# A change to a kernel

A Trainium2 kernel in Tile. Each change is traced through the code before it is run; then its result is given, and at the end why.

## The inputs

From the reference program:

~~~python
D_MODEL = 1024
BATCH = 1
SEQ = 4096
DEPTH = 1
CHUNK = 64
Q_BLOCK = 128
FOX_HEADS = 8
FOX_HEAD_DIM = 64
FOX_WIDTH = FOX_HEADS * FOX_HEAD_DIM
RET_HEADS = 4
RET_HEAD_DIM = 128
RET_WIDTH = RET_HEADS * RET_HEAD_DIM
D_MIX = FOX_WIDTH + RET_WIDTH
SPLIT_SIZES = [FOX_WIDTH, FOX_WIDTH, FOX_WIDTH, FOX_WIDTH, FOX_HEADS, RET_WIDTH, RET_WIDTH, RET_WIDTH, RET_WIDTH]
D_IN = sum(SPLIT_SIZES)
ROPE_BASE = 10000.0
NORM_EPS = 1e-6
GN_EPS = 1e-5
kernel_name = "hybrid_fox_retention_block"
_drawn_inputs = setup_inputs
def setup_inputs(seed: int = 0) -> dict:
    key = jax.random.key(seed)
    kx, kg1, kin, kfb, kout, kg2 = jax.random.split(key, 6)
    x = jax.random.normal(kx, (BATCH, SEQ, D_MODEL), jnp.float32)
    pre_norm_gain = 1.0 + 0.02 * jax.random.normal(kg1, (DEPTH, D_MODEL), jnp.float32)
    w_in = jax.random.normal(kin, (DEPTH, D_MODEL, D_IN), jnp.float32) * (D_MODEL ** -0.5)
    fox_forget_bias = jnp.linspace(1.0, 6.0, FOX_HEADS, dtype=jnp.float32)[None, :] + 0.01 * jax.random.normal(kfb, (DEPTH, FOX_HEADS), jnp.float32)
    w_out = jax.random.normal(kout, (DEPTH, D_MIX, D_MODEL), jnp.float32) * (D_MIX ** -0.5)
    post_norm_gain = 1.0 + 0.02 * jax.random.normal(kg2, (DEPTH, D_MODEL), jnp.float32)
    return {"x": x, "pre_norm_gain": pre_norm_gain, "w_in": w_in, "fox_forget_bias": fox_forget_bias, "w_out": w_out, "post_norm_gain": post_norm_gain}
def setup_inputs(seed=0):
    import zlib
    import numpy as np
    out = dict(_drawn_inputs(seed))
    spreads = {}
    factors = {}
    for name, (base, spread) in spreads.items():
        noise = np.random.default_rng([zlib.crc32(name.encode()), seed]).standard_normal(out[name].shape)
        drawn = base * np.exp(spread * noise) if base else spread * noise
        out[name] = __import__('jax').numpy.asarray(drawn.astype(out[name].dtype))
    for name, factor in factors.items():
        out[name] = (out[name] * factor).astype(out[name].dtype)
    return out
~~~

## The kernel

This version passes the check below. Parts that the changes do not touch are left out, as marked.

~~~python
import math
from contextlib import ExitStack
import concourse.bass as bass
import concourse.tile as tile
from concourse import mybir
from concourse._compat import with_exitstack
F32 = mybir.dt.float32
F32R = mybir.dt.float32r
F16 = mybir.dt.float16
BF16 = mybir.dt.bfloat16
AF = mybir.ActivationFunctionType
ALU = mybir.AluOpType
AX = mybir.AxisListType
D = 1024
KT = 8
FH = 8
RH = 4
NEG = -1.0e30
NORM_EPS = 1e-6
GN_EPS = 1e-5
# ... lines 21 to 26 stand in the diff
    tc: tile.TileContext,
    x: bass.AP,
    pre_gain: bass.AP,
    w_in: bass.AP,
    fbias: bass.AP,
    w_out: bass.AP,
    post_gain: bass.AP,
    rope: bass.AP,
    cst: bass.AP,
    chunk_decay,
    out: bass.AP,
):
    nc = tc.nc
    S = x.shape[1]
    NT = S // 128
    NB = S // 512
    x2 = x[0]
    w2 = w_in[0]
# ... lines 45 to 51 stand in the diff
    cnt = [0]
    def SB(tag, shape, dt=F32):
        cnt[0] += 1
        return sbp.tile(shape, dt, tag=tag, name=f"{tag}_{cnt[0]}", bufs=BUFS.get(tag, 1))
    def PS(tag):
        cnt[0] += 1
        return psp.tile([128, 512], F32, tag=tag, name=f"{tag}_{cnt[0]}", bufs=BUFS[tag])
    def DR(name, shape, dt=F32):
        return drp.tile(shape, dt, tag=name, name=name)
    def f32(ap):
        return ap.bitcast(F32)
    def mm(o, lhsT, rhs, start, stop):
# ... lines 64 to 82 stand in the diff
        nc.vector.tensor_scalar(out=o, in0=a, scalar1=s1, scalar2=s2, op0=op0, op1=op1)
    def stt(o, a, s, b, op0, op1):
        nc.vector.scalar_tensor_tensor(out=o, in0=a, scalar=s, in1=b, op0=op0, op1=op1)
    XT = DR("XT", [NB, KT, 128, 2, 512])
    QL = [DR(f"QL{h}", [2, 64, S]) for h in range(FH)]
    KL = [DR(f"KL{h}", [2, 64, S]) for h in range(FH)]
    CK = DR("CK", [3, FH, S])
    ZO = DR("ZO", [3, 512])
    VD = [DR(f"VD{g}", [4, 128, NT, 129], F16) for g in range(2)]
    ZD = [DR(f"ZD{g}", [4, 128, NT, 64]) for g in range(2)]
    MX = [DR(f"MX{b}", [KT, 128, 4, 128]) for b in range(NB)]
    NC1 = 256 + RH * 128 + 2 * RH
    csb = SB("csb", [128, NC1])
    tri = csb[:, 0:128]
    idf = csb[:, 128:256]
    dpt = csb[:, 256 : 256 + RH * 128].rearrange("p (h i) -> p h i", h=RH)
    kdec = csb[:, 256 + RH * 128 : 256 + RH * 128 + RH]
    epsp = csb[:, 256 + RH * 128 + RH : NC1]
    idb = SB("idb", [128, 128], BF16)
    maskT = SB("maskT", [128, 128], BF16)
    maskM = SB("maskM", [128, 128], BF16)
    gain = SB("gain", [128, KT])
    fbb = SB("fbb", [128, FH])
    wff = SB("wff", [128, KT, FH])
    nhalf = SB("nhalf", [128, 4])
    onesr = SB("onesr", [1, 128])
    vsc = [SB(f"vsc{g}", [128, 2]) for g in range(2)]
    state = [SB(f"state{h}", [128, 5, 128]) for h in range(2)]
    def setup():
        dma(gain, pre_gain[0].rearrange("(k p) -> p k", p=128))
        dma(csb, cst[:, 0:NC1])
    def setup2():
        dma(wff, w2[:, 2048 : 2048 + FH].rearrange("(k p) e -> p k e", p=128))
        dma(fbb, fbias[0:1, :].to_broadcast([128, FH]))
        nc.vector.memset(nhalf, -0.5)
        nc.vector.memset(onesr, 1.0)
        mk = SB("s2", [128, 2, 128])
        dma(mk, cst[:, NC1 : NC1 + 256].rearrange("p (a i) -> p a i", a=2))
        zo = SB("s2", [3, 512])
        nc.vector.memset(zo, 1.0)
        nc.vector.memset(zo[0:1], 0.0)
        dma(ZO, zo)
        on = SB("s2", [FH, 512])
        nc.vector.memset(on, 1.0)
        for b in range(NB):
            dma(CK[0, :, b * 512 : (b + 1) * 512], on)
        nc.vector.tensor_copy(out=idb, in_=idf)
        nc.vector.tensor_copy(out=maskT, in_=mk[:, 0, :])
        nc.vector.tensor_copy(out=maskM, in_=mk[:, 1, :])
    def w_raw(g, k):
        raw = SB("s4", [128, 4, 256])
        if g < 4:
            base = 0 if g < 2 else 2048 + FH
            src = w2[k * 128 : (k + 1) * 128, base : base + 2048].rearrange("p (s c) -> p s c", s=4)
            dma(raw, src[:, :, (g % 2) * 256 : (g % 2) * 256 + 256])
        else:
            dma(raw, wo2[k * 128 : (k + 1) * 128, :].rearrange("p (s c) -> p s c", s=4))
        return raw
    def w_split(g, k, raw):
        wt = SB("w", [128, 2, 1024 + FH], F32R)
        r = raw.rearrange("p s c -> p (s c)")
        if g == 4:
            nc.scalar.copy(out=wt[:, 0, 0:1024], in_=r)
            tt(wt[:, 1, 0:1024], r, f32(wt[:, 0, 0:1024]), ALU.subtract)
            return wt
        if g == 0:
            parts = [(r[:, 0:768], 0, 768), (wff[:, k, :], 768, 776), (r[:, 768:1024], 776, 1032)]
        else:
            parts = [(r, 0, 1024)]
        gk = gain[:, k : k + 1]
        for src, a, b in parts:
            nc.scalar.activation(out=wt[:, 0, a:b], in_=src, func=AF.Copy, scale=gk)
            stt(wt[:, 1, a:b], src, gk, f32(wt[:, 0, a:b]), ALU.mult, ALU.subtract)
        return wt
    def v_scale(g, W):
        mk = SB("sm", [128, KT])
        for k in range(KT):
            nc.vector.tensor_reduce(out=mk[:, k : k + 1], in_=f32(W[k][:, 0, 512:768]), axis=AX.X, op=ALU.max, apply_absolute_value=True)
        m1 = SB("sm", [128, 1])
        nc.vector.tensor_reduce(out=m1, in_=mk, axis=AX.X, op=ALU.max)
        p = PS("gen")
        nc.tensor.transpose(p[0:1, 0:128], m1, idf)
        m2 = SB("sm", [1, 1])
        nc.vector.tensor_reduce(out=m2, in_=p[0:1, 0:128], axis=AX.X, op=ALU.max)
        ts(m2, m2, 1e-30, 1.0 / 32.0, ALU.max, ALU.mult)
        p2 = PS("gen")
        mm(p2[:, 0:1], onesr, m2, True, True)
        nc.vector.tensor_copy(out=vsc[g][:, 1:2], in_=p2[:, 0:1])
        nc.vector.reciprocal(out=vsc[g][:, 0:1], in_=vsc[g][:, 1:2])
        ts(vsc[g][:, 0:1], vsc[g][:, 0:1], 0.5, None, ALU.mult, ALU.bypass)
    def a_load(b, i):
        xs = []
        for t in (2 * i, 2 * i + 1):
            xt_ = SB("s4", [128, D])
# ... lines 177 to 201 stand in the diff
    def a_k(b, xs, i, k, X):
        if i == 0:
            X.append(SB("xt" if b % 2 == 0 else "kc", [128, 2, 512], F32R))
        o = X[k]
        p = PS("gen")
        for t in range(2):
# ... lines 208 to 216 stand in the diff
        return o
    def unit(outs, lhs, rhss):
        for k in range(KT):
            for i, (pw, px) in enumerate(PASSES):
                for o, r in zip(outs, rhss):
                    mm(o, lhs(k, pw, px), r(k, pw, px), k == 0 and i == 0, k == KT - 1 and i == 2)
            yield k
    def unit_T(W, X, col, p):
        return unit([p], lambda k, pw, px: W[k][:, pw, col : col + 128], [lambda k, pw, px: X[k][:, px, :]])
    def unit_N(W, X, t, cols, ps):
        return unit(
            ps,
            lambda k, pw, px: X[k][:, px, t * 128 : (t + 1) * 128],
# ... lines 230 to 271 stand in the diff
        e = SB("sm", [128, n])
# ... lines 273 to 295 stand in the diff
                nc.vector.tensor_copy(out=c[:, sl], in_=p[0:FH, sl])
# ... lines 297 to 307 stand in the diff
        raws = [w_raw(0, 0)]
# ... lines 309 to 363 stand in the diff
        def __init__(self, g):
            self.g = g
            self.W, self.X, self.raws = [], [], []
            self.done = 0
        def pre(self, k):
            self.raws.append(w_raw(self.g, k))
            if k >= 2:
                self.W.append(w_split(self.g, k - 2, self.raws[k - 2]))
            if self.g < 4:
                self.X.append(xt_load(0, k))
        def finish_pre(self):
            for k in (KT - 2, KT - 1):
                self.W.append(w_split(self.g, k, self.raws[k]))
    f1, r0, r1, og = Group(1), Group(2), Group(3), Group(4)
    nxt_group = {1: r0, 2: r1, 3: og}
    def group_blocks(G):
        X = G.X
        for b in range(NB):
            nX = []
            def hook(k, b=b, nX=nX):
                if b + 1 < NB:
                    nX.append(xt_load(b + 1, k))
                else:
                    nxt_group[G.g].pre(k)
            yield b, X, hook
            G.done = b + 1
            X = nX
    def fill_f1():
        G = f1
        G.finish_pre()
        W = G.W
        yield 10000.0
        v_scale(1, W)
        for b, X, hook in group_blocks(G):
            for j in range(4):
# ... lines 399 to 405 stand in the diff
                for k in unit_N(W, X, t, ((512, 1024),), [p]):
# ... lines 407 to 434 stand in the diff
            psc.rearrange("p (c i) -> p c i", c=4),
# ... lines 436 to 486 stand in the diff
            vt = SB("s4", [128, 4, 256])
            zt = SB("s4", [128, 4, 256])
# ... lines 489 to 502 stand in the diff
                    p = PS("gen")
# ... lines 504 to 520 stand in the diff
    chunk_list = [(h, c) for h in range(FH) for c in range(NB)]
    need_f1 = [lambda n: None]
    def load_chunk(h, c):
        if h >= 4:
            need_f1[0](c + 1)
        kc = SB("kc", [128, 2, 512], F32R)
        sl = slice(c * 512, (c + 1) * 512)
        dma(f32(kc[:, 0, :]), KL[h].rearrange("w p t -> (w p) t")[:, sl])
        dma(f32(kc[0:3, 1, :]), CK[:, h, sl])
        dma(f32(kc[3:67, 1, :]), KL[h][0, :, sl])
        vt = SB("vt", [128, 4, 129], F16)
        dma(vt, VD[h // 4][h % 4, :, 4 * c : 4 * c + 4, :])
        chunks[h, c] = (kc, vt)
    xqs = {}
    lqs = {}
    def load_x(n):
        if n >= len(items):
            return
        h, qb = items[n]
        if h >= 4:
            need_f1[0](qb + 1)
        xq = SB("xq", [128, 512], F32R)
        sl = slice(qb * 512, (qb + 1) * 512)
        dma(f32(xq[0:3, :]), ZO)
        dma(f32(xq[3:67, :]), QL[h][1, :, sl])
        xqs[n] = xq
    def load_lq(n):
        if n >= len(items):
            return
        h, qb = items[n]
        lq = SB("lq", [128, 512], F32R)
        dma(f32(lq), QL[h].rearrange("w p t -> (w p) t")[:, qb * 512 : (qb + 1) * 512])
        z = SB("s2", [128, 4, 64])
        dma(z, ZD[h // 4][h % 4, :, 4 * qb : 4 * qb + 4, :])
        lqs[n] = (lq, z)
    def max_tiles(n):
        if n >= len(items):
            return
        h, qb = items[n]
        xq = xqs[n]
        mrow = SB("mrow", [128, 4, NB])
        for t in range(4):
            for c in range(qb + 1):
                kc, _ = chunks[h, c]
                diag = c == qb
                w = 128 * (t + 1) if diag else 512
                wm = max(w, 256)
                p = PS("mx")
                mm(p[:, 0:wm], xq[0:67, t * 128 : (t + 1) * 128], kc[0:67, 1, 0:wm], True, not diag)
                if diag:
# ... lines 571 to 582 stand in the diff
            pass
    def attention():
        for i in range(min(len(chunk_list), BUFS["kc"])):
            load_chunk(*chunk_list[i])
        cpos = [BUFS["kc"]]
        for n in range(4):
            load_x(n)
        for n in range(2):
# ... lines 591 to 598 stand in the diff
            _, vt = chunks_use[it["n"], kt]
            if first:
                it["acc"] = [PS("pv"), PS("pv")]
            for t in range(max(0, i), 4):
                a = it["acc"][t // 2]
                o = (t % 2) * 256
                sl = slice(t * 128, (t + 1) * 128)
                v = vt[:, kt % 4, :]
                mm(a[:, o : o + 129], ph[:, sl], v, first and t % 2 == 0, False)
                mm(a[:, o : o + 65], pl[:, sl], v[:, 0:65], False, i == t)
            if qb == NB - 1 and kt % 4 == 3 and cpos[0] < len(chunk_list):
                load_chunk(*chunk_list[cpos[0]])
                cpos[0] += 1
            if i == 1 or last:
                b = 0 if i == 1 else 1
                if b == 0:
                    it["ac"] = SB("s2", [128, 4, 129])
                nc.scalar.copy(
                    out=it["ac"][:, 2 * b : 2 * b + 2, :],
# ... lines 618 to 636 stand in the diff
            xq = xqs.pop(n)
# ... lines 638 to 644 stand in the diff
                c, kk = kt // 4, kt % 4
                kc, vt = chunks[h, c]
                chunks_use[n, kt] = (kc, vt)
                i = kt - 4 * qb
                q0 = max(0, i) * 128
                qm = min(q0, 256)
                st = PS("st")
                mm(st[:, qm:512], kc[0:67, 1, kk * 128 : (kk + 1) * 128], xq[0:67, qm:512], True, False)
                mm(st[:, qm:512], kc[:, 0, kk * 128 : (kk + 1) * 128], lq[:, qm:512], False, i < 0)
                if i >= 0:
                    mm(st[:, q0 : q0 + 128], idb, maskT, False, True)
                pf = SB("pf", [128, 512])
                ph = SB("ph", [128, 512], F16)
# ... lines 658 to 664 stand in the diff
                    em += 1
                    next(mg, None)
                if len(pvq) > LAG:
                    emit_pv()
                yield 1000.0 * (512 - q0) / 512
            drain(mg)
            load_x(n + 4)
            load_lq(n + 2)
        while pvq:
            emit_pv()
    def fill_o():
        G = og
        G.finish_pre()
        W = G.W
        gb = SB("s4", [128, D])
        dma(gb, post_gain[0:1, :].to_broadcast([128, D]))
        yield 10000.0
        banks = [0]
        def bank():
            banks[0] += 1
            return PS("gen" if attn_alive[0] else ("gen", "st", "mx")[banks[0] % 3])
        def prep(n):
            b, t = n // 4, n % 4
            mxt = SB("s4", [128, KT, 128])
            dma(mxt, MX[b][:, :, t, :].rearrange("e p d -> p e d"))
            X = []
            yield 0
            for half in range(2):
                p = bank()
                for e in range(4):
                    nc.tensor.transpose(p[:, e * 128 : (e + 1) * 128], mxt[:, half * 4 + e, :], idf)
                o = SB("xt", [128, 2, 512], F32R)
                split_bank(p, o)
# ... lines 698 to 703 stand in the diff
            if n == 0 or (n not in preps):
                preps[n] = None
                while not all((h, b) in attn_done for h in range(FH)):
                    yield -1
                flush()
                yield from prep(n)
            r0_ = n * 128
            xr = SB("s4", [128, D])
            dma(xr, x2[r0_ : r0_ + 128, :])
            y = SB("s4", [128, D])
            ss = SB("sm", [128, 4])
            X = Xs.pop(n)
            nxt = None
            for hf in range(2):
                p = bank()
                if n + 1 < NT and nxt is None and all((h, (n + 1) // 4) in attn_done for h in range(FH)):
                    flush()
                    preps[n + 1] = nxt = prep(n + 1)
                    next(nxt)
                for k in unit(
                    [p],
                    lambda k, pw, px: X[k][:, px, :],
                    [lambda k, pw, px: W[k][:, pw, hf * 512 : (hf + 1) * 512]],
                ):
# ... lines 728 to 743 stand in the diff
    def fillers():
        yield from fill_f1()
        yield from fill_r(r0)
        yield from fill_r(r1)
        yield from fill_o()
    with tc.manual_schedule():
        phase_f0()
        fg = fillers()
        alive = [True]
        def step_fill():
            try:
                tick()
                return next(fg)
            except StopIteration:
                alive[0] = False
                return -1
        def need(n):
            while f1.done < n and alive[0]:
                step_fill()
            flush()
        need_f1[0] = need
        RATIO = 1.18
        credit = 0.0
        for c in attention():
            tick()
            credit = min(credit + c * RATIO, 4000.0)
            while credit > 0 and alive[0]:
                u = step_fill()
                if u < 0:
                    break
                credit -= u
        attn_alive[0] = False
        flush()
        while alive[0]:
            if step_fill() < 0 and alive[0]:
                raise RuntimeError("the filler is blocked")
def _constants(S):
    import numpy as np
    half = 64
    f = np.float32
    inv = (f(1.0) / (f(10000.0) ** (np.arange(half, dtype=f) / f(half)))).astype(f)
    ang = (np.arange(S, dtype=f)[:, None] * inv[None, :]).astype(f)
    cos = np.cos(ang.astype(np.float64)).astype(f).T
    sin = np.sin(ang.astype(np.float64)).astype(f).T
    tab = np.stack([np.concatenate([cos, cos], 0), np.concatenate([-sin, sin], 0)], 0)
    rope = np.ascontiguousarray(tab.reshape(2, 128, S // 512, 512).transpose(2, 1, 0, 3))
    lg = np.log1p(-np.exp(np.linspace(math.log(1.0 / 32), math.log(1.0 / 512), RH)))
    dk = 128.0 ** -0.5
    i = np.arange(128)
    ii, jj = i[None, :], i[:, None]
    tri = (jj <= ii).astype(f)
    mT = np.where(jj > ii, f(NEG), f(0.0)).astype(f)
    parts = [tri, np.eye(128, dtype=f)]
    for h in range(RH):
        same = (ii // 64) == (jj // 64)
# ... lines 799 to 801 left out
        parts.append((d * np.exp(-lg[h] * (ii + 1.0)) * dk).astype(f))
    parts.append(np.stack([np.exp(lg[h] * (127.0 - i)) * dk for h in range(RH)], 1).astype(f))
    parts.append(np.stack([GN_EPS * np.exp(-2.0 * lg[h] * (i + 1.0)) for h in range(RH)], 1).astype(f))
    parts += [mT, np.ascontiguousarray(mT.T)]
    cst = np.ascontiguousarray(np.concatenate(parts, 1))
    return rope, cst, [float(np.exp(lg[h] * 128.0)) for h in range(RH)]
_INS = ["x", "pre_norm_gain", "w_in", "fox_forget_bias", "w_out", "post_norm_gain"]
def kernel(**inputs):
# ... lines 810 to 817 left out
    rope, cst, decay = _constants(shape[1])
    named = [(n, inputs[n]) for n in _INS] + [("rope", rope), ("cst", cst)]
    for name, a in named:
        a = _np.ascontiguousarray(a)
        arrays[f"in_{name}_dram"] = a
        args.append(nc.dram_tensor(f"in_{name}_dram", a.shape, _mybir.dt.from_np(a.dtype), kind="ExternalInput").ap())
# ... lines 824 to 828 left out
~~~

## The check

Each version is built for the chip and then run in the instruction-level simulator with its race detector on. The run must end, and the outputs must be finite and agree with the reference within bounds. A version can fail by a data race, a semaphore race, a deadlock, NaN or inf, wrong values, a read of memory that it has not written, or a refusal by the build. The simulator fills memory that was never written with NaN and refuses most reads of bytes that still belong to an earlier tile. Tile gives a tile its slot at its first write; tiles of one tag take their slots in the order in which the code first writes them, while other ready work may be reordered; a deadlock over slots is found when the kernel is built.

## Change 1, to the kernel above

~~~diff
--- before.py
+++ after.py
@@ -21,6 +21,7 @@
 PSHIFT = 24.0
 PASSES = ((0, 0), (0, 1), (1, 0))
 COST_MM = 216.0
+PLO_POOL = (1,)
 @with_exitstack
 def kernel_body(
     ctx: ExitStack,
@@ -45,7 +46,7 @@
     wo2 = w_out[0]
     out2 = out[0]
     KC = max(8, NB + 1)
-    BUFS = dict(w=8, xt=8, kc=KC, vt=KC, s4=7, xq=4, lq=2, s2=8, pf=2, ph=4, pl=4, sm=16, cc=2, st=2, mx=2, pv=2, gen=2)
+    BUFS = dict(w=8, xt=8, kc=KC, vt=KC, s4=6, xq=4, lq=2, s2=8, pf=3, ph=5, pl=5, sm=16, cc=2, st=2, mx=2, pv=2, gen=2)
     sbp = ctx.enter_context(tc.tile_pool(name="sbp", bufs=1))
     psp = ctx.enter_context(tc.tile_pool(name="psp", bufs=1, space=bass.MemoryType.PSUM))
     drp = ctx.enter_context(tc.tile_pool(name="drp", bufs=1, space=bass.MemoryType.DRAM))
@@ -64,19 +65,17 @@
         nc.tensor.matmul(out=o, lhsT=lhsT, rhs=rhs, start=start, stop=stop, skip_group_check=True)
     def dma(o, i):
         nc.sync.dma_start(out=o, in_=i)
-    waiting = []
-    def later(o, i, n=4):
-        waiting.append([n, o, i])
+    chains = []
+    def spawn(gen):
+        if next(gen, None) is not None:
+            chains.append(gen)
     def tick():
-        for w in waiting:
-            w[0] -= 1
-        while waiting and waiting[0][0] <= 0:
-            _, o, i = waiting.pop(0)
-            dma(o, i)
+        for c in list(chains):
+            if next(c, None) is None:
+                chains.remove(c)
     def flush():
-        while waiting:
-            _, o, i = waiting.pop(0)
-            dma(o, i)
+        while chains:
+            tick()
     def tt(o, a, b, op):
         nc.vector.tensor_tensor(out=o, in0=a, in1=b, op=op)
     def ts(o, a, s1, s2, op0, op1):
@@ -177,25 +176,29 @@
             dma(xt_, x2[b * 512 + t * 128 : b * 512 + (t + 1) * 128, :])
             xs.append(xt_)
         return xs
+    def ptt(o, a, b, op):
+        nc.gpsimd.tensor_tensor(out=o, in0=a, in1=b, op=op)
     def rstd_of(ss, n, scale, eps):
-        v = SB("sm", [128, 4])
-        ts(v[:, 0:n], ss[:, 0:n], scale, eps, ALU.mult, ALU.add)
-        r = SB("sm", [128, 4])
-        nc.gpsimd.tensor_tensor(out=r[:, 0:n], in0=v[:, 0:n], in1=nhalf[:, 0:n], op=ALU.pow)
-        a = SB("sm", [128, 4])
-        tt(a[:, 0:n], r[:, 0:n], r[:, 0:n], ALU.mult)
-        tt(a[:, 0:n], a[:, 0:n], v[:, 0:n], ALU.mult)
-        ts(a[:, 0:n], a[:, 0:n], -0.5, 1.5, ALU.mult, ALU.add)
-        tt(r[:, 0:n], r[:, 0:n], a[:, 0:n], ALU.mult)
+        v, r, a = (SB("sm", [128, 4])[:, 0:n] for _ in range(3))
+        nc.gpsimd.tensor_scalar(out=v, in0=ss[:, 0:n], scalar1=scale, scalar2=eps, op0=ALU.mult, op1=ALU.add)
+        ptt(r, v, nhalf[:, 0:n], ALU.pow)
+        ptt(a, r, r, ALU.mult)
+        ptt(a, a, v, ALU.mult)
+        nc.gpsimd.tensor_scalar(out=a, in0=a, scalar1=-0.5, scalar2=1.5, op0=ALU.mult, op1=ALU.add)
+        ptt(r, r, a, ALU.mult)
         return r
     def a_norm(xs):
         ss = SB("sm", [128, 4])
         for t in range(2):
             junk = SB("s2", [128, D], BF16)
             nc.scalar.activation(out=junk, in_=xs[t], func=AF.Square, accum_out=ss[:, t : t + 1])
+            yield 1
         r = rstd_of(ss, 2, 1.0 / D, NORM_EPS)
+        yield 1
+        yield 1
         for t in range(2):
             ts(xs[t], xs[t], r[:, t : t + 1], None, ALU.mult, ALU.bypass)
+            yield 1
     def split_bank(p, o):
         nc.scalar.copy(out=o[:, 0, :], in_=p)
         tt(o[:, 1, :], p, f32(o[:, 0, :]), ALU.subtract)
@@ -208,9 +211,12 @@
             nc.tensor.transpose(p[:, t * 128 : (t + 1) * 128], xs[t][:, k * 128 : (k + 1) * 128], idf)
         sl = slice(i * 256, i * 256 + 256)
         nc.scalar.copy(out=o[:, 0, sl], in_=p[:, 0:256])
+        yield 1
         tt(o[:, 1, sl], p[:, 0:256], f32(o[:, 0, sl]), ALU.subtract)
         if i == 1:
-            later(XT[b, k], f32(o))
+            for _ in range(3):
+                yield 1
+            dma(XT[b, k], f32(o))
     def xt_load(b, k):
         o = SB("xt", [128, 2, 512], F32R)
         dma(f32(o), XT[b, k])
@@ -230,42 +236,49 @@
             [lambda k, pw, px, c=c: W[k][:, pw, c[0] : c[1]] for c in cols],
         )
     def evac_qk(p, g, b, j):
+        ih = 1 if j < 2 else 0
         if g == 0:
             hi, lo = SB("xq", [128, 512], F32R), SB("lq", [128, 512], F32R)
         else:
             st = SB("s4", [128, 2, 512], F32R)
-            ih = 1 if j < 2 else 0
             hi, lo = st[:, ih, :], st[:, 1 - ih, :]
         nc.scalar.copy(out=hi, in_=p)
+        yield 1
         tt(lo, p, f32(hi), ALU.subtract)
+        for _ in range(3):
+            yield 1
         dst = QL if j < 2 else KL
         sl = slice(b * 512, (b + 1) * 512)
         for a in range(2):
             h = 4 * g + 2 * (j % 2) + a
             ps = slice(a * 64, (a + 1) * 64)
             if g == 0:
-                ih = 1 if j < 2 else 0
-                later(dst[h][ih, :, sl], f32(hi[ps]))
-                later(dst[h][1 - ih, :, sl], f32(lo[ps]))
+                dma(dst[h][ih, :, sl], f32(hi[ps]))
+                dma(dst[h][1 - ih, :, sl], f32(lo[ps]))
             else:
-                later(dst[h][:, :, sl].rearrange("w p t -> p w t"), f32(st[ps]))
+                dma(dst[h][:, :, sl].rearrange("w p t -> p w t"), f32(st[ps]))
     def fox_stage():
         vst = SB("s4", [128, 4, 4, 129], F16)
         nc.gpsimd.memset(vst[:, :, :, 64:65], 1.0)
         zst = SB("s4", [128, 4, 4, 64])
         return vst, zst
-    def evac_vz(pv_, pz, g, t, vst, zst):
+    def evac_vz(pv_, pz, g, b, t, vst, zst, pf_=None, ff=None):
         f = vsc[g][:, 0:1]
         pvh = pv_.rearrange("p (h d) -> p h d", h=4)
         nc.scalar.activation(out=vst[:, :, t, 0:64], in_=pvh, func=AF.Copy, scale=f)
-        stt(vst[:, :, t, 65:129], pvh, f, vst[:, :, t, 0:64], ALU.mult, ALU.subtract)
         th = SB("s2", [128, 256])
         nc.scalar.activation(out=th, in_=pz, func=AF.Tanh, scale=0.5)
+        if pf_ is not None:
+            tt(ff[:, t, :], pf_, fbb, ALU.add)
+        yield 1
+        stt(vst[:, :, t, 65:129], pvh, f, vst[:, :, t, 0:64], ALU.mult, ALU.subtract)
         stt(zst[:, :, t, :], th.rearrange("p (h d) -> p h d", h=4), 1.0, pz.rearrange("p (h d) -> p h d", h=4), ALU.add, ALU.mult)
-    def store_vz(g, b, vst, zst):
-        later(VD[g][:, :, 4 * b : 4 * b + 4, :].rearrange("h p t d -> p h (t d)"), vst.rearrange("p h t d -> p h (t d)"))
-        later(ZD[g][:, :, 4 * b : 4 * b + 4, :].rearrange("h p t d -> p h (t d)"), zst.rearrange("p h t d -> p h (t d)"))
-    def forget_block(b, ff, carry):
+        if t == 3:
+            for _ in range(3):
+                yield 1
+            dma(VD[g][:, :, 4 * b : 4 * b + 4, :].rearrange("h p t d -> p h (t d)"), vst.rearrange("p h t d -> p h (t d)"))
+            dma(ZD[g][:, :, 4 * b : 4 * b + 4, :].rearrange("h p t d -> p h (t d)"), zst.rearrange("p h t d -> p h (t d)"))
+    def forget_block(b, ff):
         n = 4 * FH
         f = ff.rearrange("p t h -> p (t h)")
         a = SB("sm", [128, n])
@@ -273,23 +286,38 @@
         y = SB("sm", [128, n])
         q = SB("sm", [128, n])
         y2 = SB("sm", [128, n])
+        yield 1
+        yield 1
         stt(a, f, -1.0, f, ALU.mult, ALU.min)
+        yield 1
         nc.scalar.activation(out=e, in_=a, func=AF.Exp)
+        yield 1
         ts(y, e, 2.0, None, ALU.add, ALU.bypass)
+        yield 1
         nc.vector.reciprocal(out=y, in_=y)
+        yield 1
         tt(y, y, e, ALU.mult)
+        yield 1
         tt(y2, y, y, ALU.mult)
+        yield 1
         ts(q, y2, 1.0 / 17.0, None, ALU.mult, ALU.bypass)
         for c in (15.0, 13.0, 11.0, 9.0, 7.0, 5.0, 3.0):
+            yield 1
             stt(q, q, 1.0 / c, y2, ALU.add, ALU.mult)
+        yield 1
         stt(q, q, 1.0, y, ALU.add, ALU.mult)
         ts(a, f, 0.0, None, ALU.min, ALU.bypass)
+        yield 1
         lf = SB("sm", [128, 4, FH])
         stt(lf.rearrange("p t h -> p (t h)"), q, -2.0, a, ALU.mult, ALU.add)
+        yield 1
+        yield 1
         p = PS("gen")
         for t in range(4):
             mm(p[0:FH, t * 128 : (t + 1) * 128], lf[:, t, :], tri, t == 0, t == 3)
+        yield 1
         c = SB("s2", [FH, 512])
+        carry = carries[-1]
         for t in range(4):
             sl = slice(t * 128, (t + 1) * 128)
             if t == 0 and carry is None:
@@ -297,11 +325,16 @@
             else:
                 prev = carry[:, 511:512] if t == 0 else c[:, t * 128 - 1 : t * 128]
                 ts(c[:, sl], p[0:FH, sl], prev, None, ALU.add, ALU.bypass)
+            yield 1
+        carries.append(c)
         st = SB("s4", [FH, 2, 512], F32R)
         nc.scalar.activation(out=st[:, 0, :], in_=c, func=AF.Copy, scale=-8.0)
+        yield 1
         stt(st[:, 1, :], c, -8.0, f32(st[:, 0, :]), ALU.mult, ALU.subtract)
-        later(CK[1:3, :, b * 512 : (b + 1) * 512].rearrange("r h t -> h r t"), f32(st))
-        return c
+        for _ in range(3):
+            yield 1
+        dma(CK[1:3, :, b * 512 : (b + 1) * 512].rearrange("r h t -> h r t"), f32(st))
+    carries = [None]
     def phase_f0():
         setup()
         xa = a_load(0, 0)
@@ -309,55 +342,61 @@
         xb = a_load(0, 1)
         raws.append(w_raw(0, 1))
         setup2()
-        a_norm(xa)
+        spawn(a_norm(xa))
+        flush()
         W = []
         X = []
         for k in range(KT):
             W.append(w_split(0, k, raws[k]))
             if k + 2 < KT:
                 raws.append(w_raw(0, k + 2))
-            a_k(0, xa, 0, k, X)
-        a_norm(xb)
+            spawn(a_k(0, xa, 0, k, X))
+            tick()
+        spawn(a_norm(xb))
+        flush()
         for k in range(KT):
-            a_k(0, xb, 1, k, X)
+            spawn(a_k(0, xb, 1, k, X))
+            tick()
         v_scale(0, W)
-        carry = None
         for b in range(NB):
             more = b + 1 < NB
             nX = []
+            todo = []
             if more:
                 xa = a_load(b + 1, 0)
                 xb = a_load(b + 1, 1)
+                todo = [(xa, 0, k) for k in range(KT)] + [(xb, 1, k) for k in range(KT)]
             ff = SB("sm", [128, 4, FH])
+            ticks = [0]
+            def f0_tick(last_k=None):
+                ticks[0] += 1
+                n = ticks[0]
+                tick()
+                if more:
+                    if n == 9:
+                        spawn(a_norm(xa))
+                    if n == 18:
+                        spawn(a_norm(xb))
+                    if n >= 28 and n % 2 == 0 and todo:
+                        xs, i, k = todo.pop(0)
+                        spawn(a_k(b + 1, xs, i, k, nX))
             for j in range(4):
                 p = PS("st")
                 for k in unit_T(W, X, j * 128, p):
-                    tick()
-                evac_qk(p, 0, b, j)
-                if more:
-                    if j == 0:
-                        a_norm(xa)
-                    else:
-                        for k in ((0, 1, 2), (3, 4, 5), (6, 7))[j - 1]:
-                            a_k(b + 1, xa, 0, k, nX)
-                    if j == 2:
-                        a_norm(xb)
+                    f0_tick()
+                spawn(evac_qk(p, 0, b, j))
             vst, zst = fox_stage()
             for t in range(4):
-                if more:
-                    a_k(b + 1, xb, 1, 2 * t, nX)
-                    a_k(b + 1, xb, 1, 2 * t + 1, nX)
                 pa = PS("mx")
                 pb = PS("pv")
                 last = not more and t == 3
                 for k in unit_N(W, X, t, ((512, 776), (776, 1032)), [pa[:, 0:264], pb[:, 0:256]]):
-                    tick()
+                    f0_tick()
                     if last:
                         f1.pre(k)
-                evac_vz(pa[:, 0:256], pb[:, 0:256], 0, t, vst, zst)
-                tt(ff[:, t, :], pa[:, 256:264], fbb, ALU.add)
-            store_vz(0, b, vst, zst)
-            carry = forget_block(b, ff, carry)
+                spawn(evac_vz(pa[:, 0:256], pb[:, 0:256], 0, b, t, vst, zst, pa[:, 256:264], ff))
+            assert not todo
+            spawn(forget_block(b, ff))
             X = nX
         flush()
     class Group:
@@ -399,7 +438,7 @@
                 p = PS("gen")
                 for k in unit_T(W, X, j * 128, p):
                     yield 3 * COST_MM
-                evac_qk(p, 1, b, j)
+                spawn(evac_qk(p, 1, b, j))
             vst, zst = fox_stage()
             for t in range(4):
                 p = PS("gen")
@@ -407,28 +446,55 @@
                     if t == 3:
                         hook(k)
                     yield 3 * COST_MM
-                evac_vz(p[:, 0:256], p[:, 256:512], 1, t, vst, zst)
-            store_vz(1, b, vst, zst)
-    def rope_evac(p, rp):
-        t1 = SB("s2", [128, 512])
+                spawn(evac_vz(p[:, 0:256], p[:, 256:512], 1, b, t, vst, zst))
+    def rope_evac(p, rp, o):
         t2 = SB("s2", [128, 512])
-        tt(t1, p, rp[:, 0, :], ALU.mult)
+        tt(o, p, rp[:, 0, :], ALU.mult)
+        yield 1
         tt(t2[0:64], p[64:128], rp[0:64, 1, :], ALU.mult)
+        yield 1
         tt(t2[64:128], p[0:64], rp[64:128, 1, :], ALU.mult)
-        tt(t1, t1, t2, ALU.add)
-        return t1
+        yield 1
+        tt(o, o, t2, ALU.add)
+    def group_norm(o, b, h, zz):
+        o3 = o.rearrange("p (c i) -> p c i", c=4)
+        mv = SB("sm", [128, 4, 2])
+        bs = SB("sm", [128, 4, 6])
+        yield 1
+        for c in range(4):
+            nc.vector.bn_stats(out=bs[:, c, :], in_=o3[:, c, :])
+            if c % 2:
+                yield 1
+        for c in range(4):
+            nc.vector.bn_aggr(out=mv[:, c, :], in_=bs[:, c, :])
+        yield 1
+        r = rstd_of(mv[:, :, 1], 4, 1.0, epsp[:, h : h + 1])
+        for _ in range(3):
+            yield 1
+        for c in range(4):
+            ts(o3[:, c, :], o3[:, c, :], mv[:, c, 0:1], r[:, c : c + 1], ALU.subtract, ALU.mult)
+            if c % 2:
+                yield 1
+        stt(o3, o3, 0.5, zz, ALU.mult, ALU.mult)
+        yield 1
+        yield 1
+        dma(MX[b][4 + h], o3)
     def retention(b, g, hh, qT, kT, vt, zt):
         h = 2 * (g - 2) + hh
         cd = chunk_decay[h]
+        cs = [slice(c * 128, (c + 1) * 128) for c in range(4)]
+        vh = slice(hh * 128, (hh + 1) * 128)
         pt = PS("gen")
         for c in range(4):
-            nc.tensor.transpose(pt[:, c * 128 : (c + 1) * 128], kT[:, c * 128 : (c + 1) * 128], idf)
+            nc.tensor.transpose(pt[:, cs[c]], kT[:, cs[c]], idf)
+        yield 4 * 109
         kd = SB("s2", [128, 512])
         nc.scalar.activation(out=kd, in_=pt, func=AF.Copy, scale=kdec[:, h : h + 1])
+        yield 0
         psc = PS("gen")
         for c in range(4):
-            sl = slice(c * 128, (c + 1) * 128)
-            mm(psc[:, sl], kT[:, sl], qT[:, sl], c == 0, c == 3)
+            mm(psc[:, cs[c]], kT[:, cs[c]], qT[:, cs[c]], c == 0, c == 3)
+        yield 4 * 218
         sT = SB("s2", [128, 512])
         tt(
             sT.rearrange("p (c i) -> p c i", c=4),
@@ -436,51 +502,48 @@
             dpt[:, h : h + 1, :].to_broadcast([128, 4, 128]),
             ALU.mult,
         )
-        yield 8 * 218
+        yield 0
         pu = PS("gen")
         for c in range(4):
-            mm(pu[:, c * 128 : (c + 1) * 128], kd[:, c * 128 : (c + 1) * 128], vt[:, c, hh * 128 : (hh + 1) * 128], c == 0, c == 3)
+            mm(pu[:, cs[c]], kd[:, cs[c]], vt[:, c, vh], c == 0, c == 3)
+        yield 4 * 218
         sa = state[hh]
         sl5 = [(4 * b + c) % 5 for c in range(5)]
         if b == 0:
             nc.vector.memset(sa[:, 0, :], 0.0)
         for c in range(4):
-            stt(sa[:, sl5[c + 1], :], sa[:, sl5[c], :], cd, pu[:, c * 128 : (c + 1) * 128], ALU.mult, ALU.add)
-        yield 4 * 218
+            stt(sa[:, sl5[c + 1], :], sa[:, sl5[c], :], cd, pu[:, cs[c]], ALU.mult, ALU.add)
+        yield 0
         po = PS("gen")
         for c in range(4):
-            sl = slice(c * 128, (c + 1) * 128)
-            mm(po[:, sl], sT[:, sl], vt[:, c, hh * 128 : (hh + 1) * 128], c == 0, False)
-            mm(po[:, sl], qT[:, sl], sa[:, sl5[c], :], False, c == 3)
-        mv = SB("sm", [128, 4, 2])
-        for c in range(4):
-            bs = SB("sm", [128, 6])
-            nc.vector.bn_stats(out=bs, in_=po[:, c * 128 : (c + 1) * 128])
-            nc.vector.bn_aggr(out=mv[:, c, :], in_=bs)
-        r = rstd_of(mv[:, :, 1], 4, 1.0, epsp[:, h : h + 1])
+            mm(po[:, cs[c]], sT[:, cs[c]], vt[:, c, vh], c == 0, False)
+            mm(po[:, cs[c]], qT[:, cs[c]], sa[:, sl5[c], :], False, c == 3)
+        yield 8 * 218
         o = SB("s2", [128, 512])
-        for c in range(4):
-            sl = slice(c * 128, (c + 1) * 128)
-            ts(o[:, sl], po[:, sl], mv[:, c, 0:1], r[:, c : c + 1], ALU.subtract, ALU.mult)
-        zz = zt[:, :, hh * 128 : (hh + 1) * 128]
-        stt(o.rearrange("p (c i) -> p c i", c=4), o.rearrange("p (c i) -> p c i", c=4), 0.5, zz, ALU.mult, ALU.mult)
-        later(MX[b][4 + h], o.rearrange("p (c i) -> p c i", c=4))
-        yield 8 * 218
+        nc.scalar.copy(out=o, in_=po)
+        spawn(group_norm(o, b, h, zt[:, :, vh]))
+        yield 0
+    def evac_r(p, t, vt, zt):
+        nc.scalar.copy(out=vt[:, t, :], in_=p[:, 0:256])
+        th = SB("s2", [128, 256])
+        nc.scalar.activation(out=th, in_=p[:, 256:512], func=AF.Tanh, scale=0.5)
+        yield 1
+        stt(zt[:, t, :], th, 1.0, p[:, 256:512], ALU.add, ALU.mult)
     def fill_r(G):
         g = G.g
         G.finish_pre()
         W = G.W
         yield 10000.0
-        pend = []
-        def pump():
-            if pend:
-                try:
-                    c = next(pend[0])
+        rets = []
+        def pump(k):
+            if k not in (3, 4, 6, 7):
+                return 0
+            while rets:
+                c = next(rets[0], None)
+                if c is not None:
                     return c
-                except StopIteration:
-                    pend.pop(0)
-                    return pump()
-            return None
+                rets.pop(0)
+            return 0
         for b, X, hook in group_blocks(G):
             rp = SB("s4", [128, 2, 512])
             dma(rp, rope[b])
@@ -489,14 +552,8 @@
             for t in range(4):
                 p = PS("gen")
                 for k in unit_N(W, X, t, ((512, 1024),), [p]):
-                    yield 3 * COST_MM
-                nc.scalar.copy(out=vt[:, t, :], in_=p[:, 0:256])
-                th = SB("s2", [128, 256])
-                nc.scalar.activation(out=th, in_=p[:, 256:512], func=AF.Tanh, scale=0.5)
-                stt(zt[:, t, :], th, 1.0, p[:, 256:512], ALU.add, ALU.mult)
-                c = pump()
-                if c:
-                    yield c
+                    yield 3 * COST_MM + pump(k)
+                spawn(evac_r(p, t, vt, zt))
             for hh in range(2):
                 qk = []
                 for j in (hh, 2 + hh):
@@ -504,17 +561,15 @@
                     for k in unit_T(W, X, j * 128, p):
                         if j == 3:
                             hook(k)
-                        yield 3 * COST_MM
-                    qk.append(rope_evac(p, rp))
-                    c = pump()
-                    if c:
-                        yield c
-                pend.append(retention(b, g, hh, qk[0], qk[1], vt, zt))
-        while True:
-            c = pump()
-            if not c:
-                break
-            yield c
+                        yield 3 * COST_MM + pump(k)
+                    o = SB("s2", [128, 512])
+                    spawn(rope_evac(p, rp, o))
+                    qk.append(o)
+                rets.append(retention(b, g, hh, qk[0], qk[1], vt, zt))
+        for _ in range(3):
+            yield 1000.0
+        while rets:
+            yield 1000.0 + pump(3)
     items = [(h, qb) for h in range(FH) for qb in range(NB)]
     attn_done = {}
     chunks = {}
@@ -571,12 +626,15 @@
                     mm(p[:, w - 128 : w], idb, maskM, False, True)
                 nc.vector.tensor_reduce(out=mrow[:, t, c : c + 1], in_=p[:, 0:w], axis=AX.X, op=ALU.max)
                 yield 1
+        spawn(max_row(xq, mrow, qb))
+    def max_row(xq, mrow, qb):
         m4 = SB("sm", [128, 4])
         nc.vector.tensor_reduce(out=m4, in_=mrow[:, :, 0 : qb + 1], axis=AX.X, op=ALU.max, negate=True)
-        yield 0
+        yield 1
         p = PS("mx")
         for t in range(4):
             nc.tensor.transpose(p[0:1, t * 128 : (t + 1) * 128], m4[:, t : t + 1], idf)
+        yield 1
         ts(xq[0:1, :], p[0:1, :], PSHIFT, None, ALU.add, ALU.bypass)
     def drain(gen):
         for _ in gen:
@@ -591,8 +649,11 @@
             load_lq(n)
         drain(max_tiles(0))
         drain(max_tiles(1))
+        flush()
         pvq = []
-        LAG = 2
+        LAG = 3
+        def plo(kt):
+            return nc.gpsimd.tensor_tensor if PLO_POOL[kt % len(PLO_POOL)] else nc.vector.tensor_tensor
         def emit_pv():
             it, kt, i, ph, pl, first, last = pvq.pop(0)
             h, qb = items[it["n"]]
@@ -618,19 +679,24 @@
                     in_=it["acc"][b].rearrange("p (t d) -> p t d", t=2)[:, :, 0:129],
                 )
             if last:
-                finish_item(it)
+                spawn(finish_item(it))
         def finish_item(it):
             h, qb = items[it["n"]]
             ac = it["ac"]
             z = it["z"]
             rec = SB("sm", [128, 4, 1])
+            o = ac[:, :, 0:64]
+            yield 1
             nc.vector.reciprocal(out=rec, in_=ac[:, :, 64:65])
+            tt(o, o, ac[:, :, 65:129], ALU.add)
+            yield 1
             ts(rec, rec, vsc[h // 4][:, 1:2], None, ALU.mult, ALU.bypass)
-            o = ac[:, :, 0:64]
-            tt(o, o, ac[:, :, 65:129], ALU.add)
+            tt(o, o, z, ALU.mult)
+            yield 1
             tt(o, o, rec.to_broadcast([128, 4, 64]), ALU.mult)
-            tt(o, o, z, ALU.mult)
-            later(MX[qb][h // 2][:, :, (h % 2) * 64 : (h % 2) * 64 + 64], o)
+            for _ in range(3):
+                yield 1
+            dma(MX[qb][h // 2][:, :, (h % 2) * 64 : (h % 2) * 64 + 64], o)
             attn_done[h, qb] = True
         chunks_use = {}
         for n, (h, qb) in enumerate(items):
@@ -638,7 +704,7 @@
             lq, z = lqs.pop(n)
             it = dict(n=n, z=z)
             mg = max_tiles(n + 2)
-            nm = 4 * (items[n + 2][1] + 1) + 2 if n + 2 < len(items) else 0
+            nm = 4 * (items[n + 2][1] + 1) + 1 if n + 2 < len(items) else 0
             steps = 4 * (qb + 1)
             em = 0
             for kt in range(steps):
@@ -658,7 +724,7 @@
                 pl = SB("pl", [128, 512], F16)
                 nc.scalar.activation(out=pf[:, q0:512], in_=st[:, q0:512], func=AF.Exp, scale=0.125)
                 nc.scalar.activation(out=ph[:, q0:512], in_=st[:, q0:512], func=AF.Exp, scale=0.125)
-                tt(pl[:, q0:512], pf[:, q0:512], ph[:, q0:512], ALU.subtract)
+                plo(kt)(out=pl[:, q0:512], in0=pf[:, q0:512], in1=ph[:, q0:512], op=ALU.subtract)
                 pvq.append((it, kt, i, ph, pl, kt == 0, kt == steps - 1))
                 tgt = (nm * (kt + 1)) // steps
                 while em < tgt:
@@ -698,6 +764,20 @@
                 X += [o[:, :, e * 128 : (e + 1) * 128] for e in range(4)]
                 yield 440
             Xs[n] = X
+        def o_half(p, y, ss, hf, gb):
+            junk = SB("s2", [128, 512], BF16)
+            nc.scalar.activation(out=junk, in_=p, func=AF.Square, accum_out=ss[:, hf : hf + 1])
+            tt(y[:, hf * 512 : (hf + 1) * 512], p, gb[:, hf * 512 : (hf + 1) * 512], ALU.mult)
+            yield 1
+        def o_final(y, ss, xr, r0_):
+            yield 1
+            ptt(ss[:, 2:3], ss[:, 0:1], ss[:, 1:2], ALU.add)
+            r = rstd_of(ss[:, 2:3], 1, 1.0 / D, NORM_EPS)
+            for _ in range(3):
+                yield 1
+            stt(y, y, r[:, 0:1], xr, ALU.mult, ALU.add)
+            yield 1
+            dma(out2[r0_ : r0_ + 128, :], y)
         Xs = {}
         for n in range(NT):
             b, t = n // 4, n % 4
@@ -728,16 +808,11 @@
                     yield 3 * COST_MM
                     if hf == 1 and nxt is not None and k in (1, 4):
                         yield next(nxt)
-                junk = SB("s2", [128, 512], BF16)
-                nc.scalar.activation(out=junk, in_=p, func=AF.Square, accum_out=ss[:, hf : hf + 1])
-                tt(y[:, hf * 512 : (hf + 1) * 512], p, gb[:, hf * 512 : (hf + 1) * 512], ALU.mult)
+                spawn(o_half(p, y, ss, hf, gb))
             if nxt is not None:
                 for c in nxt:
                     yield c
-            tt(ss[:, 2:3], ss[:, 0:1], ss[:, 1:2], ALU.add)
-            r = rstd_of(ss[:, 2:3], 1, 1.0 / D, NORM_EPS)
-            stt(y, y, r[:, 0:1], xr, ALU.mult, ALU.add)
-            later(out2[r0_ : r0_ + 128, :], y)
+            spawn(o_final(y, ss, xr, r0_))
         flush()
     preps = {}
     attn_alive = [True]
~~~

### Trace

1. Hunks in order.
- `PLO_POOL = (1,)`: every `pl` subtract goes to GpSimd.
- `BUFS`: s4 7→6, pf 2→3, ph 4→5, pl 4→5.
- `later`/`waiting` become `spawn`/`chains`; `tick` advances each chain one yield.
- `rstd_of` moves to GpSimd; `a_norm`, `a_k`, `evac_qk`, `evac_vz`, `forget_block` become generators, the last four with their own DMAs; `carries` list.
- `phase_f0`: tick-numbered spawning; gen, st, mx, pv banks.
- `fill_f1`: spawned evacuations.
- `rope_evac`, `group_norm`, `retention`, `evac_r`, `fill_r`: `pump(k)` inside units; s2, sm, gen.
- `max_row` spawned; `nm` ends in `+ 1` instead of `+ 2`; `LAG = 3`; `finish_item` spawned.
- `o_half`, `o_final` spawned.

2. Space. One s4 slot less frees 4128 bytes (`vst`, 4·4·129·2); pf adds 2048, ph and pl 1024 each: net −32 bytes. PSUM stays 2+2+2+2 = 8 banks. Space refuses nothing.

3. Legality on GpSimd. The Trainium skill, page "PSUM — Partial Sum Buffer", states that GpSimd has no PSUM access. `pl`, `pf`, `ph`, `ss`, `mv`, `nhalf`, `epsp` all come from `SB`; `group_norm` works on `o` after `nc.scalar.copy(out=o, in_=po)`. No PSUM operand arrives there. Whether the builder accepts the fp32−f16 subtract or the pointer `scalar2=epsp[:, h : h + 1]` on GpSimd, the Trainium skill does not say.

4. Rule for what follows. Dependencies come from trace order, so a read traced before its writer reads unwritten or stale bytes. A generator with m yields ends on tick m after its spawn.

5. `phase_f0`, 64 ticks a block. `a_norm` has 6 yields: spawned at 9 and 18, its last `ts` runs at 14 and 23, before the first `a_k` at 28. Even n from 28 to 58 gives 16 spawns, so `todo` empties. The last `a_k` (i=1, 4 yields) stores XT at tick 62. `evac_vz` writes `ff[:, 3, :]` at its spawn, before `forget_block` is spawned. `forget_block` appends `c` within about 30 ticks, well before the next block reads `carries[-1]` some 64 ticks later. The final `flush()` finishes block 7.

6. gen in `phase_f0`. `forget_block` yields 2+6+7+1+1+2 = 19 times before `p = PS("gen")`: matmuls at tick 19, reads at 20 to 23. `a_k` tiles begin at 28 and are read one tick after. Two slots suffice.

7. Does group 1 read CK, QL or VD early? `need(n)` steps until `f1.done >= n`, then calls `flush()`, which completes the spawned `evac_vz` for t=3 before the loads of VD and ZD are traced. For `MX`, `attn_done` is set after the DMA, and `fill_o` flushes before `prep`. Both reads have traced writers.

8. Is `xq[0:1]` written before item n+2 reads it? `max_row` has 2 yields, spawned at the latest in `drain(mg)` of item n. The main loop calls `tick()` on every attention yield, and item n+1 has at least 4. The row is written inside item n+1 at the latest. For items 0 and 1, the new `flush()` closes it. On mx: the `max_row` tile is written at one tick and read at the next; each `max_tiles` tile is written and reduced in one step, so no third tile waits on an untraced reader.

9. `LAG = 3`. `ph` and `pl` are appended, then emitted when `len(pvq) > 3`: at most 4 live of 5. The kc slot reload is traced three steps after the last score matmul on it. `xq`, 4 slots: `load_x(n + 4)` follows the last read of xq n.

10. gen in `fill_r`, 2 slots, the tight place. `pump` acts at k = 3, 4, 6, 7 while the unit's `p` holds one slot. `retention` has 8 stages: `pt` written, `pt` read, `psc` written, read, `pu`, read, `po`, read. Writes fall on k=3 and 6, reads on k=4 and 7. Each block has 8 units, 32 pump calls, and 2 retentions, 16 stages; an exhausted generator is popped within the same call, so the parity holds. The k=3 tile needs the previous unit's slot. `rope_evac` reads `p` at spawn and ticks 1 and 2. The spawn occurs in the step that also traces k=0; `step_fill` ticks before each step, so k=1 and k=2 carry ticks 1 and 2, and k=3 carries `tt(o, o, t2, ALU.add)` before `pump(3)`. The slot is free in time. The k=6 tile takes the slot read at k=4, and the next unit takes the slot read at k=7.

11. Are `qT`, `kT` complete at the first stage? By step 10 the final add is traced at tick 3, just ahead of `pump(3)`. In the tail, three `yield 1000.0` supply ticks 1 to 3, and the first `pump(3)` follows tick 3. `c = next(rets[0], None)` with `is not None` handles the `yield 0` stages; `while rets` ends once the list is popped. `state` is finished before the next group's memset.

12. s4 with 6 slots in `fill_r`. Retention hh=0 of block b is pumped in units 7 and 8; hh=1 in units 1 and 2 of block b+1. At the start of b+1: old `vt`, `zt` live, `rp` of b read for the last time at tick 2, new `rp`, `vt`, `zt`: 5 to 6. In the last block, `pre(k)` at j=3 holds up to 3 raws beside `rp`, `vt`, `zt`: exactly 6, raw k−2 being split in the same call. At the group boundary the tail empties `rets`, the two raws are split at `finish_pre`, and only old `zt` lingers. In `fill_f1` the last hook has `vst`, `zst` and 3 raws: 5.

13. s4 in `phase_f0`: `xa`, `xb` are 4 tiles, `vst`, `zst` 2, total 6 from tick 41. The previous `vst`, `zst` are stored at tick 4; `forget_block`'s `st` is written near tick 25 and stored by 29, when the count is 5. The `a_load` DMAs at block start meet old `vst`, `zst`: 6. In the prologue: 4 x tiles plus 2 raws, each new raw after a split: 6.

14. s4 in `fill_o`: `gb`, `xr`, `y`, next `mxt`, previous `xr`, `y` until tick 4 to 5: 6. `mxt` n+1 is preceded by `flush()`, which finishes `o_final`. `y` n is first written after a full unit. The count fits.

15. s2, 8 slots, during retention: `z` of up to three items, `ac` up to 2, `qT`, `kT`, `kd`, `sT`, `evac_r`'s `th`, and the next head's `o`, `t2`, or `group_norm`'s `o`. A coincidence can reach 9 or more: z of n (finishing), n+1, n+2, `ac`, `qT`, `kT`, `kd`, `sT`, next `o`. During unit 7 the next `o` does not yet exist; `kd` is freed at k=3 of unit 8, after the `o` and `t2` of unit 7 appear at its start: q, k, kd, sT, o, t2 = 6, plus z of two items and often an `ac` = 9. The earlier code held q, k, kd, sT, t1, t2 at the same point, also 6, but finished items sooner. Under the written order a ninth tile whose slot frees only through later instructions on its own engine is a cycle; whether this occurs depends on the interleave set by `credit`, which cannot be formed on paper.

16. Weighing. No read of unwritten bytes and no certain fault was found. The riskiest new access is `retention`'s read of `kT` at `pump(3)`, closed by `tick()` preceding `next(fg)` in `step_fill`. The open risks are a slot deadlock on s2 or s4, then a refusal of a GpSimd operand. A pass is forecast, narrowly.

Verdict before the run: it passes the check (chance of passing: 52 in 100).

### Result

The version deadlocked.

~~~text
DeadlockException: Deadlock detected!
Tile s2_4612_21796 (needed by I-21824, InstTensorTensor from kernel.py::80) is waiting for a slot of tag 's2' of pool 'sbp' (bufs=8); all of that tag's slots are held by s2_4489_21332, s2_4506_21390, s2_4532_21485, s2_4578_21673, s2_4595_21740, s2_4602_21761, s2_4610_21793, s2_4611_21795.
Tile gen_4633_21872 (needed by I-21873, InstMatmult from kernel.py::65) is waiting for a slot of tag 'gen' of pool 'psp' (bufs=2); all of that tag's slots are held by gen_4556_21573, gen_4613_21798.
If the tiles on a line above must be live at the same time, raise bufs= for their tag or give some of them another tag.
  line 900, in kernel: with _tile.TileContext(nc) as tc:
~~~

## Trying a fix

Step 15 found it: nine live `s2` tiles at the start of unit 8. Likely `z` 4489, 4532, 4595; `ac` 4602; `qT` 4506; `kd` 4578; `sT` 4610; `o` 4611. `t2` 4612 waits; `gen` 4556, 4613 then block `pu` 4633. Tag `pf` has room.

~~~diff
--- before.py
+++ after.py
@@ -449,5 +449,5 @@
                 spawn(evac_vz(p[:, 0:256], p[:, 256:512], 1, b, t, vst, zst))
     def rope_evac(p, rp, o):
-        t2 = SB("s2", [128, 512])
+        t2 = SB("pf", [128, 512])
         tt(o, p, rp[:, 0, :], ALU.mult)
         yield 1
@@ -489,5 +489,5 @@
             nc.tensor.transpose(pt[:, cs[c]], kT[:, cs[c]], idf)
         yield 4 * 109
-        kd = SB("s2", [128, 512])
+        kd = SB("pf", [128, 512])
         nc.scalar.activation(out=kd, in_=pt, func=AF.Copy, scale=kdec[:, h : h + 1])
         yield 0
~~~

No bytes are added. Attention frees each `pf` tile within its own step, so with `kd` and `t2` the tag reaches three of three. `s2` falls to seven at the reported point, and to eight where a short item leaves two `ac` tiles alive beside three `z`, `qT`, `sT` and `o`. The remaining risks are a GpSimd operand refused later in the build and a fault in the part of the schedule not yet reached. Chance of passing: 68 in 100.

The patched version passed the check.

The run confirms that the shortage on `s2` is gone and that the build accepts the GpSimd operands; the patched version was not run on a chip. It cures the fault: two tiles leave the crowded tag, and no order is added on `s2`. It gives up `pf` room: attention may be left with one slot while `kd` and `t2` are live. Neither line was tested alone.

## Why change 1 failed

A ninth tile, first written while eight are still to be read, therefore waits for a release written after its own write. The release of `kd` cannot come: it is the `pu` matmul, which waits for a `gen` slot. Of the two `gen` tiles in the message, 4556 is the `p` that the two writes of `t2` still have to read, and 4613 is the `p` of unit 8, whose readers come later. Before the change the tag also had eight slots, but `LAG = 2` and an inline `finish_item` released `z` at step 1 of the next item; the window was shorter, which likely protected these lines.

On a chip. The build stops while the instructions are being ordered, so no program exists and nothing reaches a chip.

The trace in hindsight. Step 15 reached the right tag and place, then dropped it: "depends on the interleave set by `credit`, which cannot be formed on paper". The interleave is plain Python over printed costs. Step 16 then forecast a pass over a counted 9 against 8 that no line closed.

The count reached 9 by two errors that cancel. "q, k, kd, sT, o, t2 = 6" keeps `kT`, whose last reader is the `psc` matmul at k=6 of unit 7, so the filler needs 5. "z of two items" drops the third, which the step had listed just before: `load_lq(n + 2)` is written before item n's last `emit_pv`, giving three `z` and an `ac`. The earlier code's six fell at the end of unit 8, not "at the same point".

Step 10's "The slot is free in time" assumed that `t2` gets its slot, which tied `gen` to `s2` unnoticed.

The refusal of a GpSimd operand feared in step 16 did not come: the patched version keeps those instructions and passes.

To carry over. When a change delays the last readers of tiles (a longer `LAG`, a spawned epilogue) while two interleaved streams share a tag, add the peak live counts of both streams, releasing each tile at its last reader. A sum above `bufs` stands as a deadlock forecast where every release depends on the waiting write, through data, a slot of another tag or engine order, unless the interleave is worked out and excludes it. A release that is only written later, and can run without the waiting write, makes a wait and no deadlock.
